# A change to a kernel

A Trainium2 kernel in Tile. Each change is traced through the code before it is run; then its result is given, and at the end why.

## The inputs

From the reference program:

~~~python
D_MODEL = 1024
BATCH = 1
SEQ = 1024
DEPTH = 2
GRID_W = 64
CTX_LEN = 256
Q_BLOCK = 128
ROPE_THETA = 10000.0
EPS = 1e-6
N_MOD = 6
MLA_HEADS = 8
MLA_NOPE = 64
MLA_ROPE = 32
MLA_V = 64
MLA_Q_RANK = 384
MLA_KV_RANK = 256
POOL_WINDOWS = (2, 4, 8, 16)
POOL_WIDTH = 512
POOL_GROUP = POOL_WIDTH // len(POOL_WINDOWS)
MIX0_IN = MLA_Q_RANK + MLA_KV_RANK + MLA_ROPE + POOL_WIDTH
MIX0_OUT = MLA_HEADS * MLA_V + POOL_WIDTH
GQA_HEADS = 8
GQA_KV_HEADS = 2
GQA_HEAD_DIM = 128
GQA_GROUP = GQA_HEADS // GQA_KV_HEADS
GQA_Q_W = GQA_HEADS * GQA_HEAD_DIM
GQA_KV_W = GQA_KV_HEADS * GQA_HEAD_DIM
D_FF = 2816
CONV_W = 3
N_EVEN = (DEPTH + 1) // 2
N_ODD = DEPTH // 2
kernel_name = 'hybrid_mla_pool_gqa_convffn_dit'
_drawn_inputs = setup_inputs
def setup_inputs(seed: int = 0) -> dict:
    key = jax.random.key(seed)
    ks = iter(jax.random.split(key, 32))
    D = D_MODEL
    def normal(shape, scale=1.0):
        return jax.random.normal(next(ks), shape, jnp.float32) * scale
    def gain(shape):
        return 1.0 + 0.05 * normal(shape)
    return {
        'x': normal((BATCH, SEQ, D)),
        'c': normal((BATCH, D)),
        'ctx': normal((BATCH, CTX_LEN, D)),
        'c_ctx': normal((D,)),
        'w_mod': normal((DEPTH, D, N_MOD * D), D ** -0.5),
        'b_mod': normal((DEPTH, N_MOD * D), 0.02),
        'mix0_w_in': normal((N_EVEN, D, MIX0_IN), D ** -0.5),
        'mla_g_q': gain((N_EVEN, MLA_Q_RANK)),
        'mla_w_uq': normal((N_EVEN, MLA_Q_RANK, MLA_HEADS * (MLA_NOPE + MLA_ROPE)), MLA_Q_RANK ** -0.5),
        'mla_g_kv': gain((N_EVEN, MLA_KV_RANK)),
        'mla_w_uk': normal((N_EVEN, MLA_KV_RANK, MLA_HEADS * MLA_NOPE), MLA_KV_RANK ** -0.5),
        'mla_w_uv': normal((N_EVEN, MLA_KV_RANK, MLA_HEADS * MLA_V), MLA_KV_RANK ** -0.5),
        'pool_w': normal((N_EVEN, len(POOL_WINDOWS), POOL_GROUP, POOL_GROUP), POOL_GROUP ** -0.5),
        'pool_scale': gain((N_EVEN, POOL_WIDTH)),
        'mix0_w_out': normal((N_EVEN, MIX0_OUT, D), MIX0_OUT ** -0.5),
        'gqa_w_in': normal((N_ODD, D, GQA_Q_W + 2 * GQA_KV_W), D ** -0.5),
        'gqa_g_q': gain((N_ODD, GQA_HEAD_DIM)),
        'gqa_g_k': gain((N_ODD, GQA_HEAD_DIM)),
        'gqa_w_out': normal((N_ODD, GQA_Q_W, D), GQA_Q_W ** -0.5),
        'ffn_w_up': normal((DEPTH, D, 2 * D_FF), D ** -0.5),
        'ffn_conv_w': normal((DEPTH, CONV_W, D_FF), CONV_W ** -0.5),
        'ffn_conv_b': normal((DEPTH, D_FF), 0.02),
        'ffn_w_down': normal((DEPTH, D_FF, D), D_FF ** -0.5),
        'g_final': gain((D,)),
    }
def setup_inputs(seed=0):
    import zlib
    import numpy as np
    out = dict(_drawn_inputs(seed))
    spreads = {}
    factors = {'ctx': 3.414,
     'mla_g_q': 8.0,
     'mla_g_kv': 5.288,
     'gqa_g_q': 8.0,
     'gqa_g_k': 8.0,
     'ffn_conv_b': 5.111}
    for name, (base, spread) in spreads.items():
        noise = np.random.default_rng([zlib.crc32(name.encode()), seed]).standard_normal(out[name].shape)
        drawn = base * np.exp(spread * noise) if base else spread * noise
        out[name] = __import__('jax').numpy.asarray(drawn.astype(out[name].dtype))
    for name, factor in factors.items():
        out[name] = (out[name] * factor).astype(out[name].dtype)
    return out
~~~

## The kernel

This version passes the check below. Parts that the changes do not touch are left out, as marked.

~~~python
import numpy as np
import concourse.bass as bass
import concourse.tile as tile
from concourse import mybir
F32 = mybir.dt.float32
F32R = mybir.dt.float32r
BF16 = mybir.dt.bfloat16
AF = mybir.ActivationFunctionType
ALU = mybir.AluOpType
AX = mybir.AxisListType
PSUM = bass.MemoryType.PSUM
D = 1024
NLAT = 1024
NCTX = 256
T = NLAT + NCTX
GRID_W = 64
EPS = 1e-6
# ... lines 18 to 23 stand in the diff
def f32(ap):
    return ap.bitcast(F32)
def backbone(tc, a):
    nc = tc.nc
    V, S, P, PE, dma = nc.vector, nc.scalar, nc.gpsimd, nc.tensor, nc.sync
    live = []
    def pool(name, bufs, side, space=None):
        kw = {} if space is None else {"space": space}
        if space is None:
            kw["side"] = side
        cm = tc.tile_pool(name=name, bufs=bufs, reuse_waits="tile", **kw)
        p = cm.__enter__()
        live.append(cm)
        def close():
            live.remove(cm)
            cm.__exit__(None, None, None)
        return p, close
    def mm3(out, pairs, first=True, last=True):
        n = 3 * len(pairs)
        i = 0
        for (wh, wl), (xh, xl) in pairs:
            for w, x in ((wh, xh), (wh, xl), (wl, xh)):
                PE.matmul(out, w, x, start=first and i == 0, stop=last and i == n - 1)
                i += 1
    cpool, _ = pool("const", 1, "left")
    ident = cpool.tile([128, 128], F32, name="ident")
# ... lines 50 to 61 stand in the diff
    V.memset(epst, EPS)
    wpool, _ = pool("w", 1, "left")
    def wsplit(src, n=1024, p=None, tag="w"):
        p = p or wpool
        raw = wpool.tile([128, 1024], F32, name="raw", tag="raw", bufs=2)
        dma.dma_start(raw[:, :n], src)
        hi = p.tile([128, 1024], F32R, name="whi", tag=tag + "h", bufs=2)
        lo = p.tile([128, 1024], F32R, name="wlo", tag=tag + "l", bufs=2)
        P.tensor_scalar(out=hi[:, :n], in0=raw[:, :n], scalar1=1.0, scalar2=0.0, op0=ALU.mult, op1=ALU.add)
        V.tensor_sub(lo[:, :n], raw[:, :n], f32(hi[:, :n]))
        return hi, lo
    def wk(w, k, m0=0, m1=128):
        return tuple(x[:, k * 128 + m0 : k * 128 + m1] for x in w)
    class Tmp:
        def __init__(self, p, **bufs):
            self.p, self.bufs = p, bufs
        def __call__(self, tag, n, dt=F32):
            t = self.p.tile([128, 512], dt, name=tag, tag=tag, bufs=self.bufs[tag])
            return t[:, :n]
        def pair(self, n):
            return self("hi", n, F32R), self("lo", n, F32R)
    def newton(v, ss, n, width, tmp, dst):
        S.activation(v, ss, AF.Identity, scale=1.0 / width, bias=epst[:, 0:1])
        ln = tmp("y", n)
        S.activation(ln, v, AF.Ln)
        S.activation(dst, ln, AF.Exp, scale=-0.5)
        V.tensor_mul(ln, dst, dst)
        V.scalar_tensor_tensor(out=v, in0=ln, scalar=-0.5, in1=v, op0=ALU.mult, op1=ALU.mult)
        V.scalar_tensor_tensor(out=dst, in0=v, scalar=1.5, in1=dst, op0=ALU.add, op1=ALU.mult)
# ... lines 91 to 111 stand in the diff
        PE.matmul(bank, ones, hi, start=True, stop=False)
        PE.matmul(bank, ones, lo, start=False, stop=True)
        newton(acc, bank, n, width, tmp, dst)
    def norm_mod(xs, n, m, first, tmp, psb, dsts):
        r = tmp("r", n)
        rms(xs, n, D, tmp, psb, r)
        for k, (x, (hi, lo)) in enumerate(zip(xs, dsts)):
# ... lines 119 to 149 stand in the diff
    hp, close_hp = pool("h0", 1, "left")
    def alloc_h(p, c, bufs):
        n = CH[c][1]
        if n == 512:
            return [tuple(p.tile([128, 512], F32R, name="h", tag="h", bufs=bufs) for _ in "hl") for _ in range(8)]
        res = []
        for _ in range(4):
            t = [p.tile([128, 2, 256], F32R, name="h", tag="h", bufs=bufs) for _ in "hl"]
            res += [tuple(x[:, j, :] for x in t) for j in (0, 1)]
        return res
    ps, close_ps = pool("psa", 1, None, PSUM)
# ... lines 161 to 167 stand in the diff
        xin[c] = []
        if c == 2:
            for k2 in range(4):
                t = xp.tile([128, 2, 256], F32, name="xin", tag="xin", bufs=4)
                dma.dma_start(t, a["xc"][:, 2 * k2 : 2 * k2 + 2, :])
                xin[c] += [t[:, 0, :], t[:, 1, :]]
        else:
            for k in range(8):
                if k % 2 == 0:
                    t2 = row(k // 2 % 2, name="xin")
                t = t2[:, k % 2 * 512 : k % 2 * 512 + 512]
                dma.dma_start(t, a["xl"][k, :, c0 : c0 + n])
# ... lines 180 to 199 stand in the diff
    d_kr = tc.dram_tile([2, 32, T], F32, name="d_kr")
    d_po = tc.dram_tile([4, 2, 128, T], F32, name="d_po")
    win = {}
    order = [4, 5, 6, 7, 8, 9, 3, 2, 1, 0]
    def getw(i):
# ... lines 205 to 213 stand in the diff
            c0, n = CH[c]
            xs = [raw[i][c] for i in m]
            r = tmp("r", n)
            rms(xs, n, width, tmp, psb, r)
            for i, x in enumerate(xs):
                V.scalar_tensor_tensor(out=x, in0=x, scalar=cols[:, gcol + i : gcol + i + 1], in1=r, op0=ALU.mult, op1=ALU.mult)
                hi, lo = (t[:, c0 : c0 + n] for t in parts[i])
                S.copy(hi, x)
                V.tensor_sub(lo, x, f32(hi))
    def rope_eo(e, o, c, dst, rows, keep):
        c0, n = CH[c]
        if c < 2:
            cs, sn = rt[:rows, 0, c0 : c0 + n], rt[:rows, 1, c0 : c0 + n]
            res = []
            for x, y, op in ((e, o, ALU.subtract), (o, e, ALU.add)):
# ... lines 229 to 231 left out
                P.tensor_tensor(out=r, in0=r, in1=r2, op=op)
                res.append(r)
        else:
            res = [e, o]
        for i, r in enumerate(res):
            hi, lo = (t[:rows] for t in tmp.pair(n))
            S.copy(hi, r)
# ... lines 239 to 244 stand in the diff
            prow = row(0, name="prow")
            P.memset(prow[:, 0:PADL], 0.0)
            P.memset(prow[:, PADL + NLAT : PADC], 0.0)
            P.memset(prow[:, PADC + NCTX : PADW], 0.0)
        if mt in range(4, 9):
            rr = row(mt % 2, name="lr")
            raw[mt] = {c: rr[:, CH[c][0] : CH[c][0] + CH[c][1]] for c in CH}
        for c in (0, 2, 1):
            c0, n = CH[c]
# ... lines 254 to 257 left out
            if mt < 4:
                o = PADL + c0 if c < 2 else PADC
                S.copy(prow[:, o : o + n], b)
            elif mt < 9:
                S.copy(raw[mt][c], b)
            else:
                rope_eo(b[0:32], b[32:64], c, lambda i, z: d_kr[z, 16 * i : 16 * i + 16, c0 : c0 + n], 32, 16)
        if mt == 5:
# ... lines 266 to 274 stand in the diff
            while step < wd:
                h0, h1 = (1, 0) if step == 1 else (step // 2, step // 2)
                nxt = row(1, name="psum")
                if step == 1:
                    P.tensor_add(nxt[:, 1:PADW], prow[:, 0 : PADW - 1], prow[:, 1:PADW])
                    lo_, hi_ = 1, PADW
                else:
                    P.tensor_add(nxt[:, lo_ + h0 : hi_ - h0], cur[:, lo_ : hi_ - 2 * h0], cur[:, lo_ + 2 * h0 : hi_])
                    lo_, hi_ = lo_ + h0, hi_ - h0
                cur, step = nxt, step * 2
            for s0, n in ((PADL, NLAT), (PADC, NCTX)):
                V.tensor_mul(cur[:, s0 : s0 + 8], cur[:, s0 : s0 + 8], edge[:, mt, 0:8])
                V.tensor_mul(cur[:, s0 + n - 8 : s0 + n], cur[:, s0 + n - 8 : s0 + n], edge[:, mt, 8:16])
                V.scalar_tensor_tensor(
# ... lines 289 to 310 stand in the diff
        c0, n = CH[c]
        xs = [tuple(t[:, c0 : c0 + n] for t in cq[k]) for k in range(3)]
        e, o = psb()[:, :n], psb()[:, :n]
# ... lines 314 to 321 stand in the diff
    kb, qb = [kq[0], kq[2]], [kq[1], kq[3]]
    wv = wsplit(a["wuv"])
    for t in range(10):
        t0 = t * 128
        b = psb()
        mm3(b, [((ckv[k][0][:, t0 : t0 + 128], ckv[k][1][:, t0 : t0 + 128]), tuple(x[:, k * 512 : k * 512 + 512] for x in wv)) for k in range(2)])
        b4 = b.rearrange("p (h d) -> p h d", d=64)
        for par in (0, 1):
            hi = vt[t][:, par::2, par * 64 : par * 64 + 64]
            lo = vt[t][:, par::2, 64 - par * 64 : 128 - par * 64]
            S.copy(hi, b4[:, par::2, :])
            V.tensor_sub(lo, b4[:, par::2, :], f32(hi))
    for i in (0, 1):
        for j in (0, 1):
            dma.dma_start(f32(kb[i][j][64:96, :]), d_kr[j])
    close_ps()
# ... lines 338 to 423 stand in the diff
            mm3(st[:, pc : pc + n], [(wk(w, k), tuple(t[:, c0 : c0 + n] for t in cq[k])) for k in range(3)])
        for c, pc in ((2, 1280), (0, 1536), (1, 2048)):
            c0, n = CH[c]
# ... lines 427 to 443 stand in the diff
                return (vt[t][:, h, :],)
            def done(q0, i=i, j=j):
                def f(out):
                    t = ap.tile([128, 256], F32, name="vlo", tag="vlo", bufs=1)
                    d0, s0 = i * 64, 64 - i * 64
                    S.copy(t[d0 : d0 + 64, :], out[s0 : s0 + 64, :])
                    V.tensor_add(al[j][d0 : d0 + 64, q0 : q0 + 256], out[d0 : d0 + 64, :], t[d0 : d0 + 64, :])
                return f
# ... lines 452 to 466 stand in the diff
    HB = 40
    def xs_of(c):
        c0, n = CH[c]
        return [xc[:, k, :] if c == 2 else xl[k][:, c0 : c0 + n] for k in range(8)]
    for k in range(8):
        dma.dma_start(xl[k], a["xl"][k])
    dma.dma_start(xc, a["xc"])
    ps, close_ps = pool("psd", 1, None, PSUM)
    def psb(name="b"):
        return ps.tile([128, 512], F32, name=name, tag="b", bufs=8)
    def project(ws, groups, ops, l):
        jobs = [(g, mt) for g in range(len(groups)) for mt in range(8)]
        got = {}
# ... lines 480 to 483 left out
        for i, (g, mt) in enumerate(jobs):
# ... lines 485 to 494 left out
    A = {}
    for c in (0, 2, 1):
        c0, n = CH[c]
        A[c] = alloc_h(hp, c, HB)
        for k in range(8):
            hi, lo = A[c][k]
            if k < 4:
                src = al[k][:, c0 : c0 + n]
                S.copy(hi, src)
                V.tensor_sub(lo, src, f32(hi))
            else:
                dma.dma_start(f32(hi), d_po[k - 4, 0, :, c0 : c0 + n])
# ... lines 507 to 514 stand in the diff
            for c in ((0, 2), (1,))[g]:
                H[c] = alloc_h(hp, c, HB)
                norm_mod(xs_of(c), CH[c][1], mod[0, 1 if c == 2 else 0], 3, tmp, psb, H[c])
# ... lines 518 to 524 stand in the diff
        def up(f, s):
            if f < NF and (f, s) not in W:
# ... lines 527 to 533 stand in the diff
        mods = list(mods)
        for f in range(NF):
            acts[f] = [row(f % 2, F32R, nm) for nm in ("ah", "al")]
            g = fp.tile([128, 1284], F32, name="g", tag="g", bufs=2)
            for z in (0, 1025) + ((1026, 1283) if 2 in chunks else ()):
                P.memset(g[:, z : z + 1], 0.0)
# ... lines 540 to 550 left out
            def mix(c):
                c0, n = CH[c]
# ... lines 553 to 562 left out
                S.copy(hi, s)
                V.tensor_sub(lo, s, f32(hi))
            if 2 in chunks:
                gate(0); up(f + 1, 0); gate(2); upper(0); upper(2); mix(2)
                down(f)
                gate(1); up(f + 1, 1); upper(1); mix(0); mix(1)
            else:
# ... lines 570 to 580 stand in the diff
                        mm3(b, [(wk(W[e, 2], d), tuple(x[:, c0 : c0 + n] for x in acts[e])) for e in (f - 1, f)])
# ... lines 582 to 593 stand in the diff
    close_xcp()
# ... lines 595 to 600 stand in the diff
    tmp = Tmp(tp, x=1, y=2, z=1, hi=2, lo=2, r=1)
    rc = tp.tile([128, NLAT], F32, name="rc")
    rs = tp.tile([128, NLAT], F32, name="rs")
    dma.dma_start(rc, a["rc"])
    dma.dma_start(rs, a["rs"])
    k1 = [[row(g, F32R, f"k1{g}{h}") for h in "hl"] for g in (0, 1)]
    qtiles = {}
    def q_of(h, c):
        if h < 4:
            return qx[h][:, CH[c][0] : CH[c][0] + CH[c][1]]
        if (h, c) not in qtiles:
            qtiles[h, c] = hp.tile([128, 512], F32, name="q", tag="h", bufs=HB)
        return qtiles[h, c]
    def rope1(b, c, gcol, dst, n):
        c0 = CH[c][0]
        t = tmp("y", n)
        V.scalar_tensor_tensor(out=t, in0=b, scalar=cols[:, gcol : gcol + 1], in1=rc[:, c0 : c0 + n], op0=ALU.mult, op1=ALU.mult)
        for d0 in (0, 64):
            s0 = 64 - d0
            V.scalar_tensor_tensor(
                out=dst[d0 : d0 + 64], in0=b[s0 : s0 + 64], scalar=cols[s0 : s0 + 64, gcol : gcol + 1],
                in1=rs[s0 : s0 + 64, c0 : c0 + n], op0=ALU.mult, op1=ALU.mult,
# ... lines 623 to 629 stand in the diff
    def kpart(g, c):
        c0, n = CH[c]
        b = psb("k")[:, :n]
        mm3(b, [(wk(win[8 + g], k), H[c][k]) for k in range(8)])
        r, t = tmp("r", n), tmp("z", n)
        if c < 2:
            rms([b], n, 128, tmp, psb, r)
            rope1(b, c, G1K, t, n)
            V.tensor_mul(t, t, r)
        else:
            rms([b], n, 128, tmp, psb, r)
            V.scalar_tensor_tensor(out=t, in0=b, scalar=cols[:, G1K : G1K + 1], in1=r, op0=ALU.mult, op1=ALU.mult)
# ... lines 642 to 678 stand in the diff
        b = psb("rt")
# ... lines 680 to 710 stand in the diff
    close_vp()
    ps, close_ps = pool("pse", 1, None, PSUM)
# ... lines 713 to 727 stand in the diff
            H[g] = alloc_h(hp, g, HB)
            norm_mod(xs_of(g), 512, mod[1, 0], 3, tmp, psb, H[g])
    close_n()
    ffn(1, H, (0, 1), ())
    tmp, close_n = norm_pool("n3")
    for c in (0, 1):
        c0, n = CH[c]
        r = tmp("r", n)
        xs = xs_of(c)
# ... lines 737 to 747 left out
def _rope(dim):
    rows = NLAT // GRID_W
# ... lines 750 to 755 left out
def layout(i):
# ... lines 757 to 790 left out
    edge = np.ones((4, 16), np.float32)
# ... lines 792 to 818 left out
~~~

## The check

Each version is built for the chip and then run in the instruction-level simulator with its race detector on. The run must end, and the outputs must be finite and agree with the reference within bounds. A version can fail by a data race, a semaphore race, a deadlock, NaN or inf, wrong values, a read of memory that it has not written, or a refusal by the build. The simulator fills memory that was never written with NaN and refuses most reads of bytes that still belong to an earlier tile. Tile gives a tile its slot at its first write; tiles of one tag take their slots in the order in which the code first writes them, while other ready work may be reordered; a deadlock over slots is found when the kernel is built.

## Change 1, to the kernel above

~~~diff
--- before.py
+++ after.py
@@ -18,6 +18,7 @@
 DFF = 2816
 NF = DFF // 128
 WINDOWS = (2, 4, 8, 16)
+LAG = 4
 CH = {0: (0, 512), 1: (512, 512), 2: (1024, 256)}
 PADL, PADC, PADW = 8, 8 + 1024 + 8, 1024 + 256 + 24
 GQ, GKV, PSC, G1Q, G1K, GFIN, NCOL = 0, 3, 5, 9, 10, 11, 19
@@ -50,12 +51,10 @@
     cols = cpool.tile([128, NCOL], F32, name="cols")
     bmod = cpool.tile([128, 2, 48], F32, name="bmod")
     convw = cpool.tile([128, 2, 4, NF], F32, name="convw")
-    edge = cpool.tile([128, 4, 16], F32, name="edge")
     ones = cpool.tile([128, 128], F32R, name="ones")
     sel = cpool.tile([128, 240], F32R, name="sel")
     epst = cpool.tile([128, 1], F32, name="epst")
     mod = {(l, w): cpool.tile([128, 48], F32, name=f"mod{l}{w}") for l in (0, 1) for w in (0, 1)}
-    rq = cpool.tile([128, 8, 8], F32, name="rq")
     V.memset(f32(ones), 1.0)
     V.memset(f32(sel), 0.0)
     V.memset(f32(sel[:, 112:128]), 1.0)
@@ -91,21 +90,13 @@
     def rms(xs, n, width, tmp, psb, dst):
         bank = psb("ss")[:, :n]
         acc = tmp("x", n)
-        acc2 = tmp("z", n) if len(xs) > 4 else None
         for j, x in enumerate(xs):
             if j == 0:
                 S.activation(acc, x, AF.Square)
-            elif j == 1 and acc2 is not None:
-                S.activation(acc2, x, AF.Square)
             else:
                 sq = tmp("y", n)
                 S.activation(sq, x, AF.Square)
-                if acc2 is not None and j in (3, 5):
-                    P.tensor_add(acc2, acc2, sq)
-                else:
-                    V.tensor_add(acc, acc, sq)
-        if acc2 is not None:
-            V.tensor_add(acc, acc, acc2)
+                (V if j >= len(xs) - 2 else P).tensor_add(acc, acc, sq)
         hi, lo = tmp.pair(n)
         S.copy(hi, acc)
         V.tensor_sub(lo, acc, f32(hi))
@@ -119,31 +110,51 @@
             sh = m[:, first * 8 + k : first * 8 + k + 1]
             sc = m[:, first * 8 + 8 + k : first * 8 + 9 + k]
             t = tmp("y", n)
-            V.scalar_tensor_tensor(out=t, in0=x, scalar=sc, in1=r, op0=ALU.mult, op1=ALU.mult)
-            S.activation(hi, t, AF.Identity, bias=sh)
-            V.scalar_tensor_tensor(out=lo, in0=t, scalar=sh, in1=f32(hi), op0=ALU.add, op1=ALU.subtract)
+            if k % 2 == 0:
+                V.scalar_tensor_tensor(out=t, in0=x, scalar=sc, in1=r, op0=ALU.mult, op1=ALU.mult)
+                S.activation(hi, t, AF.Identity, bias=sh)
+                V.scalar_tensor_tensor(out=lo, in0=t, scalar=sh, in1=f32(hi), op0=ALU.add, op1=ALU.subtract)
+            else:
+                P.tensor_mul(t, x, r)
+                P.tensor_scalar(out=t, in0=t, scalar1=sc, scalar2=sh, op0=ALU.mult, op1=ALU.add)
+                S.copy(hi, t)
+                V.tensor_sub(lo, t, f32(hi))
     rowp, _ = pool("row", 1, "left")
     def row(which, dt=F32, name="row"):
         return rowp.tile([128, PADW], dt, name=name, tag=f"row{which}", bufs=2)
-    modp, close_modp = pool("modp", 1, "right")
-    silc = [modp.tile([128, D], F32, name=f"silc{w}") for w in (0, 1)]
-    wmp, close_wmp = pool("wm", 1, "right")
-    for w in (0, 1):
-        dma.dma_start(silc[w], a["cvec"][w].partition_broadcast(128))
-        S.activation(silc[w], silc[w], AF.Silu)
     dma.dma_start(bmod, a["bmod"])
-    def mod_cols(p, l, n, k, whos):
-        wm = p.tile([128, D], F32, name="wm", tag="wm", bufs=2)
-        junk = p.tile([128, D], BF16, name="junk", tag="junk", bufs=1)
+    def tables(name):
+        tc.keep_in_program_order(S.preload_act_table_set(name))
+    def open_mod(name):
+        p, close = pool(name, 1, "right")
+        tables("silu_and_others")
+        sil = []
+        for w in (0, 1):
+            t = p.tile([128, D], F32, name=f"silc{w}")
+            dma.dma_start(t, a["cvec"][w].partition_broadcast(128))
+            S.activation(t, t, AF.Silu)
+            sil.append(t)
+        return p, sil, close
+    def mod_cols(l, n, k, whos):
         i = n * 8 + k
+        if i % 3 == 2:
+            wm = modp.tile([128, D], F32, name="wm", tag="wm", bufs=1)
+        else:
+            wm = wpool.tile([128, D], F32, name="wm", tag="raw", bufs=2)
         dma.dma_start(wm, a["wmod"][l, i])
         for j, w in enumerate(whos):
+            if j == len(whos) - 1:
+                out = wm
+            else:
+                out = modp.tile([128, D], BF16, name="junk", tag="junk", bufs=1)
             V.tensor_tensor_reduce(
-                out=wm if j == len(whos) - 1 else junk, in0=wm, in1=silc[w], op0=ALU.mult, op1=ALU.add,
+                out=out, in0=wm, in1=silc[w], op0=ALU.mult, op1=ALU.add,
                 scale=1.0, scalar=bmod[:, l, i : i + 1], accum_out=mod[l, w][:, i : i + 1],
             )
             if n in (1, 4):
                 P.tensor_scalar(out=mod[l, w][:, i : i + 1], in0=mod[l, w][:, i : i + 1], scalar1=1.0, scalar2=1.0, op0=ALU.mult, op1=ALU.add)
+    modp, silc, close_modp = open_mod("mod0")
+    tables("natural_log_exp_and_others")
     cqp, close_cqp = pool("cqp", 1, "left")
     cq = [[cqp.tile([128, T], F32R, name=f"cq{i}{h}") for h in "hl"] for i in range(3)]
     ckv = [[cqp.tile([128, T], F32R, name=f"ckv{i}{h}") for h in "hl"] for i in range(2)]
@@ -161,7 +172,7 @@
     def psb(name="b"):
         return ps.tile([128, 512], F32, name=name, tag="b", bufs=8)
     xp, close_xp = pool("xin", 1, "right")
-    tmp = Tmp(xp, x=1, z=1, y=3, hi=1, lo=1, r=1)
+    tmp = Tmp(xp, x=2, y=4, hi=1, lo=1, r=1)
     xin = {}
     for c in (0, 2, 1):
         c0, n = CH[c]
@@ -180,20 +191,25 @@
                 xin[c].append(t)
         if c == 0:
             for k in range(8):
-                mod_cols(wmp, 0, 0, k, (0, 1))
-                mod_cols(wmp, 0, 1, k, (0, 1))
+                mod_cols(0, 0, k, (0,))
+                mod_cols(0, 1, k, (0,))
                 if k == 0:
                     dma.dma_start(cols, a["cols"])
                     dma.dma_start(ident, a["ident"])
                     dma.dma_start(convw, a["convw"])
-                    dma.dma_start(edge, a["edge"])
     H = {}
     for c in (0, 2, 1):
         H[c] = alloc_h(hp, c, 40)
+        if c == 2:
+            for k in range(8):
+                mod_cols(0, 0, k, (1,))
+                mod_cols(0, 1, k, (1,))
         norm_mod(xin[c], CH[c][1], mod[0, 1 if c == 2 else 0], 0, tmp, psb, H[c])
     close_xp()
     tp, close_tp = pool("ta", 1, "right")
     tmp = Tmp(tp, x=2, y=2, hi=2, lo=2, r=1)
+    edge = tp.tile([128, 4, 16], F32, name="edge")
+    dma.dma_start(edge, a["edge"])
     rt = tp.tile([128, 2, NLAT], F32, name="rt")
     dma.dma_start(rt, a["rt"])
     d_qr = tc.dram_tile([4, 128, T], F32, name="d_qr")
@@ -205,9 +221,15 @@
         if i < len(order) and order[i] not in win:
             win[order[i]] = wsplit(a["win0"][order[i]])
     getw(0)
-    mods = [(0, n, k) for n in (3, 4, 2, 5) for k in range(8)]
+    mods = [(0, n, k) for n in (2, 3) for k in range(8)]
     raw = {}
-    pw = None
+    ph = tp.tile([128, 512], F32R, name="ph")
+    pl = tp.tile([128, 512], F32R, name="pl")
+    praw = wpool.tile([128, 1024], F32, name="raw", tag="raw", bufs=2)
+    dma.dma_start(praw[:, :512], a["pw"])
+    P.tensor_scalar(out=ph, in0=praw[:, :512], scalar1=1.0, scalar2=0.0, op0=ALU.mult, op1=ALU.add)
+    V.tensor_sub(pl, praw[:, :512], f32(ph))
+    pools = []
     d_parts = {}
     def lowrank(m, parts, width, gcol):
         for c in (0, 2, 1):
@@ -239,6 +261,21 @@
             V.tensor_sub(lo, r, f32(hi))
             dma.dma_start(dst(i, 0), f32(hi[:keep]))
             dma.dma_start(dst(i, 1), f32(lo[:keep]))
+    def pool_out(g, d):
+        for c in (0, 2, 1):
+            c0, n = CH[c]
+            o = PADL + c0 if c < 2 else PADC
+            b = psb()[:, :n]
+            hi, lo = tmp.pair(n)
+            S.copy(hi, d[:, o : o + n])
+            V.tensor_sub(lo, d[:, o : o + n], f32(hi))
+            mm3(b, [(wk((ph, pl), g), (hi, lo))])
+            hi, lo = tmp.pair(n)
+            sc = cols[:, PSC + g : PSC + g + 1]
+            S.activation(hi, b, AF.Identity, scale=sc)
+            V.scalar_tensor_tensor(out=lo, in0=b, scalar=sc, in1=f32(hi), op0=ALU.mult, op1=ALU.subtract)
+            dma.dma_start(d_po[g, 0, :, c0 : c0 + n], f32(hi))
+            dma.dma_start(d_po[g, 1, :, c0 : c0 + n], f32(lo))
     for idx, mt in enumerate(order):
         w = win[mt]
         if mt < 4:
@@ -266,9 +303,9 @@
             lowrank((4, 5), ckv, 256, GKV)
         if mt == 8:
             lowrank((6, 7, 8), cq, 384, GQ)
-        for _ in range(4):
+        for _ in range(2):
             if mods:
-                mod_cols(wmp, *mods.pop(0), (0, 1))
+                mod_cols(*mods.pop(0), (0, 1))
         if mt < 4:
             wd = WINDOWS[mt]
             cur, step = prow, 1
@@ -289,22 +326,9 @@
                     out=cur[:, s0 : s0 + n], in0=cur[:, s0 : s0 + n], scalar=1.0 / wd, in1=prow[:, s0 : s0 + n],
                     op0=ALU.mult, op1=ALU.subtract,
                 )
-            if pw is None:
-                pw = wsplit(a["pw"], 512)
-            for c in (0, 2, 1):
-                c0, n = CH[c]
-                o = PADL + c0 if c < 2 else PADC
-                b = psb()[:, :n]
-                hi, lo = tmp.pair(n)
-                S.copy(hi, cur[:, o : o + n])
-                V.tensor_sub(lo, cur[:, o : o + n], f32(hi))
-                mm3(b, [(wk(pw, mt), (hi, lo))])
-                hi, lo = tmp.pair(n)
-                sc = cols[:, PSC + mt : PSC + mt + 1]
-                S.activation(hi, b, AF.Identity, scale=sc)
-                V.scalar_tensor_tensor(out=lo, in0=b, scalar=sc, in1=f32(hi), op0=ALU.mult, op1=ALU.subtract)
-                dma.dma_start(d_po[mt, 0, :, c0 : c0 + n], f32(hi))
-                dma.dma_start(d_po[mt, 1, :, c0 : c0 + n], f32(lo))
+            pools.append((mt, cur))
+        if len(pools) > 1:
+            pool_out(*pools.pop(0))
     close_hp()
     we, wo = wsplit(a["weo"][0], 384), wsplit(a["weo"][1], 384)
     for c in (0, 2, 1):
@@ -314,8 +338,9 @@
         mm3(e, [(wk(we, k), xs[k]) for k in range(3)])
         mm3(o, [(wk(wo, k), xs[k]) for k in range(3)])
         rope_eo(e, o, c, lambda i, z: d_qr[2 * i + z, :, c0 : c0 + n], 128, 128)
+    pool_out(*pools.pop(0))
     close_tp()
-    close_wmp()
+    close_modp()
     ap, close_ap = pool("att0", 1, "right")
     vt = [ap.tile([128, 8, 128], F32R, name=f"v{t}") for t in range(10)]
     kq = [[ap.tile([128, T], F32R, name=f"{x}{i}{h}") for h in "hl"] for i in (0, 1) for x in "kq"]
@@ -338,86 +363,100 @@
     al = [row(j % 2, name=f"al{j}") for j in range(4)]
     psS, close_psS = pool("psS", 1, None, PSUM)
     class Attn:
-        def __init__(self, p, psp, half):
-            self.p, self.ps, self.half, self.pend = p, psp, half, None
-        def scores(self, qh, ql, kh, kl, q0, spans, sc):
+        def __init__(self, p, psp, half, lag):
+            self.p, self.ps, self.half, self.lag = p, psp, half, lag
+            self.slot, self.units, self.late = 0, [], None
+        def stage(self, qh, ql, kh, kl, q0, steps, sc, *weigh):
             st = self.ps.tile([128, 2560], F32, name="S", tag="S", bufs=1)
-            late = []
-            rows = []
-            for i, (base, pieces) in enumerate(spans):
-                tot = sum(w for _, _, w in pieces)
-                rows.append((i, base, tot))
-                for j, (pc, kc, w) in enumerate(pieces):
+            mx = [self.p.tile([128, 4], F32, name="mx", tag="mx", bufs=6) for _ in (0, 1)]
+            got = [0, 0]
+            probs = []
+            for pieces, maxima in steps:
+                for i, pc, kc, w in pieces:
                     qs = slice(q0 + i * 128, q0 + i * 128 + 128)
                     o = st[:, pc : pc + w]
                     PE.matmul(o, qh[:, qs], kh[:, kc : kc + w], start=True, stop=False)
                     PE.matmul(o, qh[:, qs], kl[:, kc : kc + w], start=False, stop=False)
                     PE.matmul(o, ql[:, qs], kh[:, kc : kc + w], start=False, stop=True)
-                    yield
-                    if i == 1 and j == 0:
-                        self.soft(st, rows[0], sc)
-                if i == 1:
-                    self.soft(st, rows[1], sc)
-        def soft(self, st, r, sc):
-            i, base, tot = r
-            s = st[:, base : base + tot]
-            mx = self.p.tile([128, 1], F32, name="mx", tag="mx", bufs=8)
-            V.reduce_max(mx, s, axis=AX.X)
-            scale, neg = sc(i)
-            V.tensor_scalar(out=mx, in0=mx, scalar1=neg, scalar2=-1.0 if neg is scale else 1.0, op0=ALU.mult, op1=ALU.mult)
-            pr = self.p.tile([128, T], F32, name="p", tag="p", bufs=4)
-            sm = self.p.tile([128, 1], F32, name="sm", tag="sm", bufs=8)
-            S.activation(pr[:, :tot], s, AF.Exp, scale=scale, bias=mx[:, 0:1], accum_out=sm[:, 0:1])
+                for i, pc, w, row in maxima:
+                    V.reduce_max(mx[i][:, got[i] : got[i] + 1], st[:, pc : pc + w], axis=AX.X)
+                    got[i] += 1
+                    if row:
+                        probs.append(self.soft(st[:, row[0] : row[1]], mx[i], got[i], *sc(i)))
+                self.slot += 1
+                if self.units and self.units[0][0] <= self.slot:
+                    self.unit()
+            self.weigh(probs, *weigh)
+        def soft(self, s, mx, pieces, scale, neg):
+            nb = mx[:, 2:3]
+            if pieces == 2:
+                V.tensor_scalar(out=nb, in0=mx[:, 0:1], scalar1=mx[:, 1:2], scalar2=neg, op0=ALU.max, op1=ALU.mult)
+            else:
+                V.tensor_scalar(out=nb, in0=mx[:, 0:1], scalar1=neg, scalar2=1.0, op0=ALU.mult, op1=ALU.mult)
+            n = s.shape[-1]
+            if n == T:
+                pr = self.p.tile([128, T], F32, name="p", tag="p", bufs=5)
+            else:
+                pr = self.p.tile([128, n], F32, name="pc", tag="pc", bufs=2)
+            sm = self.p.tile([128, 1], F32, name="sm", tag="sm", bufs=6)
+            S.activation(pr, s, AF.Exp, scale=scale, bias=nb, accum_out=sm[:, 0:1])
             V.reciprocal(sm, sm)
-            P.tensor_scalar(out=pr[:, :tot], in0=pr[:, :tot], scalar1=sm[:, 0:1], scalar2=1.0, op0=ALU.mult, op1=ALU.mult)
-            self.cur.append(pr)
+            P.tensor_scalar(out=pr, in0=pr, scalar1=sm[:, 0:1], scalar2=1.0, op0=ALU.mult, op1=ALU.mult)
+            return pr
         def weigh(self, probs, kts, pos, pv, done):
-            out = self.ps.tile([128, 256], F32, name="pv", tag="pv", bufs=1)
+            out = []
             n = len(kts)
-            todo = []
             for u in range(0, n, 2):
-                tb = self.ps.tile([128, 512], F32, name="T", tag="T", bufs=2)
-                for j in (0, 1):
-                    for i in (0, 1):
-                        c = pos(i, kts[u + j])
-                        PE.transpose(tb[:, (2 * j + i) * 128 : (2 * j + i) * 128 + 128], probs[i][:, c : c + 128], ident)
-                hi = self.half("th")
-                lo = self.half("tl")
-                S.copy(hi, tb)
-                V.tensor_sub(lo, tb, f32(hi))
-                todo.append((u, hi, lo))
-                yield
-                if len(todo) > 1:
-                    self.pvmm(out, pv, kts, *todo.pop(0), n)
-            while todo:
-                self.pvmm(out, pv, kts, *todo.pop(0), n)
-                yield
-            done(out)
-        def pvmm(self, out, pv, kts, u, hi, lo, n):
-            for j in (0, 1):
-                t = kts[u + j]
-                ms = pv(t)
-                h, l = hi[:, j * 256 : j * 256 + 256], lo[:, j * 256 : j * 256 + 256]
-                ops = [(ms[0], h), (ms[0], l)] + ([(ms[1], h)] if len(ms) > 1 else [])
-                for x, (st, mv) in enumerate(ops):
-                    PE.matmul(out, st, mv, start=(u + j == 0 and x == 0), stop=(u + j == n - 1 and x == len(ops) - 1))
-        def stage(self, sc_args, w_args):
-            self.cur = []
-            ga = self.scores(*sc_args) if sc_args else iter(())
-            gb = self.weigh(*self.pend) if self.pend else iter(())
-            la = lb = True
-            while la or lb:
-                la = la and next(ga, 0) is None
-                lb = lb and next(gb, 0) is None
-            self.pend = (self.cur,) + w_args if sc_args else None
-    LAT = ((0, ((0, 0, 512), (512, 512, 512), (1024, 1024, 256))), (1280, ((1280, 1024, 256), (1536, 0, 512), (2048, 512, 512))))
-    CTX = ((0, ((0, 1024, 256),)), (512, ((512, 1024, 256),)))
+                def first(u=u):
+                    if u == 0:
+                        out.append(self.ps.tile([128, 256], F32, name="pv", tag="pv", bufs=1))
+                    tb = self.ps.tile([128, 512], F32, name="T", tag="T", bufs=2)
+                    for j in (0, 1):
+                        for i in (0, 1):
+                            c = pos(i, kts[u + j])
+                            PE.transpose(tb[:, (2 * j + i) * 128 : (2 * j + i) * 128 + 128], probs[i][:, c : c + 128], ident)
+                    hi, lo = self.half("th"), self.half("tl")
+                    S.copy(hi, tb)
+                    V.tensor_sub(lo, tb, f32(hi))
+                    def second():
+                        for j in (0, 1):
+                            ms = pv(kts[u + j])
+                            h, l = hi[:, j * 256 : j * 256 + 256], lo[:, j * 256 : j * 256 + 256]
+                            ops = [(ms[0], h), (ms[0], l)] + ([(ms[1], h)] if len(ms) > 1 else [])
+                            for x, (st, mv) in enumerate(ops):
+                                PE.matmul(out[0], st, mv, start=(u + j == 0 and x == 0), stop=(u + j == n - 1 and x == len(ops) - 1))
+                        if u + 2 == n:
+                            done(out[0])
+                    return second
+                self.units.append((self.slot + self.lag, first))
+        def unit(self):
+            late = self.units.pop(0)[1]()
+            if self.late:
+                self.late()
+            self.late = late
+        def flush(self):
+            while self.units:
+                self.unit()
+            if self.late:
+                self.late()
+            self.late = None
+    LAT = (
+        ([(0, 0, 0, 512)], []),
+        ([(0, 512, 512, 512)], [(0, 0, 1024, None)]),
+        ([(0, 1024, 1024, 256), (1, 1280, 1024, 256)], [(0, 1024, 256, (0, 1280))]),
+        ([(1, 1536, 0, 512)], [(1, 1280, 768, None)]),
+        ([(1, 2048, 512, 512)], [(1, 2048, 512, (1280, 2560))]),
+    )
+    CTX = (([(0, 0, 1024, 256), (1, 512, 1024, 256)], [(0, 0, 256, (0, 256)), (1, 512, 256, (512, 768))]),)
     def lat_pos(i, t):
         return t * 128 if i == 0 else (256 + t * 128 if t < 8 else (t - 8) * 128)
-    at = Attn(ap, psS, lambda name: ap.tile([128, 512], F32R, name=name, tag=name, bufs=2))
+    at = Attn(ap, psS, lambda name: ap.tile([128, 512], F32R, name=name, tag=name, bufs=2), LAG)
     SC0 = 96 ** -0.5
+    wqk = {0: wsplit(a["wqk"][0], 640)}
+    in_order = tc.manual_schedule(engines={mybir.EngineType.PE})
+    in_order.__enter__()
     for j in range(4):
-        w = wsplit(a["wqk"][j], 640)
+        w = wqk.pop(j)
         st = psS.tile([128, 2560], F32, name="S", tag="S", bufs=1)
         for c, pc in ((0, 0), (1, 512), (2, 1024)):
             c0, n = CH[c]
@@ -427,17 +466,24 @@
             mm3(st[:, pc : pc + n], [(wk(w, 3 + k), tuple(t[:, c0 : c0 + n] for t in ckv[k])) for k in range(2)])
         for i in (0, 1):
             src = st[i * 64 : i * 64 + 64]
+            h = 2 * j + i
+            for z in (0, 1):
+                dma.dma_start(f32(qb[i][z][64:80, :]), d_qr[z, h * 16 : h * 16 + 16, :])
+                dma.dma_start(f32(qb[i][z][80:96, :]), d_qr[2 + z, h * 16 : h * 16 + 16, :])
             hi, lo = qb[i]
             S.copy(hi[0:64, :], src[:, 0:1280])
             V.tensor_sub(lo[0:64, :], src[:, 0:1280], f32(hi[0:64, :]))
+            if at.units:
+                at.unit()
             hi, lo = kb[i]
             for d0, s0, n in ((1024, 1280, 256), (0, 1536, 1024)):
                 S.copy(hi[0:64, d0 : d0 + n], src[:, s0 : s0 + n])
                 V.tensor_sub(lo[0:64, d0 : d0 + n], src[:, s0 : s0 + n], f32(hi[0:64, d0 : d0 + n]))
-            h = 2 * j + i
-            for z in (0, 1):
-                dma.dma_start(f32(qb[i][z][64:80, :]), d_qr[z, h * 16 : h * 16 + 16, :])
-                dma.dma_start(f32(qb[i][z][80:96, :]), d_qr[2 + z, h * 16 : h * 16 + 16, :])
+            if at.units:
+                at.unit()
+        at.flush()
+        if j < 3:
+            wqk[j + 1] = wsplit(a["wqk"][j + 1], 640)
         for i in (0, 1):
             h = 2 * j + i
             def pv(t, h=h):
@@ -452,15 +498,18 @@
             ops = tuple(x[0:96, :] for x in qb[i] + kb[i])
             for q0 in (1024, 0, 256, 512, 768):
                 if q0 == 1024:
-                    at.stage(ops + (q0, CTX, lambda i: (SC0, SC0)), ((8, 9), lambda i, t: (t - 8) * 128, pv, done(q0)))
+                    at.stage(*ops, q0, CTX, lambda i: (SC0, -SC0), (8, 9), lambda i, t: (t - 8) * 128, pv, done(q0))
                 else:
-                    at.stage(ops + (q0, LAT, lambda i: (SC0, SC0)), (tuple(range(10)), lat_pos, pv, done(q0)))
-    at.stage(None, None)
+                    at.stage(*ops, q0, LAT, lambda i: (SC0, -SC0), tuple(range(10)), lat_pos, pv, done(q0))
+    at.flush()
+    in_order.__exit__(None, None, None)
     close_psS()
     close_ap()
     close_cqp()
     xlp, _ = pool("x", 1, "left")
     xl = [xlp.tile([128, NLAT], F32, name=f"x{k}") for k in range(8)]
+    modp, silc, close_modp = open_mod("mod1")
+    tables("natural_log_exp_and_others")
     xcp, close_xcp = pool("xc", 1, "right")
     xc = xcp.tile([128, 8, NCTX], F32, name="xc")
     hp, close_hp = pool("h", 1, "left")
@@ -507,8 +556,10 @@
                 dma.dma_start(f32(lo), d_po[k - 4, 1, :, c0 : c0 + n])
     def norm_pool(name):
         np_, close = pool(name, 1, "right")
-        return Tmp(np_, x=2, z=2, y=4, hi=2, lo=2, r=2), close
+        return Tmp(np_, x=2, y=2, hi=1, lo=1, r=1), close
     tmp, close_n = norm_pool("n0")
+    for k in range(8):
+        mod_cols(0, 4, k, (0, 1))
     H = {}
     for g, mt in project(a["wout0"], ((0, 2), (1,)), A, 0):
         if mt == 7:
@@ -518,7 +569,7 @@
     close_n()
     def ffn(l, H, chunks, mods):
         fp, close_fp = pool(f"ffn{l}", 1, "right")
-        order = [c for c in (0, 2, 1) if c in chunks]
+        dp, close_dp = pool(f"dn{l}", 1, "right")
         width = 1284 if 2 in chunks else 1026
         G0 = {0: 1, 1: 513, 2: 1027}
         W = {}
@@ -527,7 +578,7 @@
                 W[f, s] = wsplit(a["wup"][l, 2 * f + s])
         def down(f):
             if (f, 2) not in W:
-                W[f, 2] = wsplit(a["wdn"][l, f], p=fp, tag="dn")
+                W[f, 2] = wsplit(a["wdn"][l, f], p=dp, tag="dn")
         up(0, 0)
         up(0, 1)
         acts = {}
@@ -570,11 +621,11 @@
                 gate(0); up(f + 1, 0); gate(1); upper(0); mix(0)
                 down(f)
                 up(f + 1, 1); upper(1); mix(1)
-            for _ in range(3):
+            for _ in range(4):
                 if mods:
-                    mod_cols(fp, *mods.pop(0))
+                    mod_cols(*mods.pop(0))
             if f % 2 == 1:
-                for c in order:
+                for c in chunks:
                     c0, n = CH[c]
                     for d in range(8):
                         b = psb("d")[:, :n]
@@ -582,12 +633,14 @@
                         x = xs_of(c)[d]
                         m = mod[l, 1 if c == 2 else 0]
                         V.scalar_tensor_tensor(out=x, in0=b, scalar=m[:, 40 + d : 41 + d], in1=x, op0=ALU.mult, op1=ALU.add)
+        close_dp()
         close_fp()
-    mods1 = [(1, n, k, (0, 1) if n < 2 else (0,)) for n in (0, 1, 2, 3, 4, 5) for k in range(8)]
+        tables("natural_log_exp_and_others")
+    mods1 = [(0, 5, k, (0, 1)) for k in range(8)] + [(1, n, k, (0, 1) if n < 2 else (0,)) for n in range(6) for k in range(8)]
     ffn(0, H, (0, 1, 2), mods1)
     tmp, close_n = norm_pool("n1")
     H = {}
-    for c in (0, 2, 1):
+    for c in (0, 1, 2):
         H[c] = alloc_h(hp, c, HB)
         norm_mod(xs_of(c), CH[c][1], mod[1, 1 if c == 2 else 0], 0, tmp, psb, H[c])
     close_n()
@@ -595,6 +648,7 @@
     close_modp()
     vp, close_vp = pool("v1", 1, "right")
     v1 = [[vp.tile([128, 256], F32R, name=f"v1{t}{h}") for h in "hl"] for t in range(10)]
+    rq, nrq = (vp.tile([128, 8, 8], F32, name=n) for n in ("rq", "nrq"))
     qlp, close_qlp = pool("q1", 1, "right")
     qx = [qlp.tile([128, NLAT], F32, name=f"q1{h}") for h in range(4)]
     tp, close_tp = pool("tb", 1, "right")
@@ -623,7 +677,7 @@
             )
         P.tensor_add(dst, dst, t)
     win = {}
-    order = [8, 9] + list(range(8))
+    order = [0, 1, 8, 9, 2, 3, 4, 5, 6, 7]
     def getw(i):
         if i < len(order) and order[i] not in win:
             win[order[i]] = wsplit(a["win1"][order[i]])
@@ -642,37 +696,45 @@
         hi, lo = (x[:, c0 : c0 + n] for x in k1[g])
         S.copy(hi, t)
         V.tensor_sub(lo, t, f32(hi))
+    ssq = {c: psb("ssq") for c in (0, 1)}
+    def qpart(h, c):
+        b = psb("q")
+        mm3(b, [(wk(win[h], k), H[c][k]) for k in range(8)])
+        sq, (hi, lo) = tmp("y", 512), tmp.pair(512)
+        S.activation(sq, b, AF.Square)
+        P.tensor_scalar(out=hi, in0=sq, scalar1=1.0, scalar2=0.0, op0=ALU.mult, op1=ALU.add)
+        V.tensor_sub(lo, sq, f32(hi))
+        st = sel[:, 112 - 16 * h : 240 - 16 * h]
+        PE.matmul(ssq[c], st, hi, start=h == 0, stop=False)
+        PE.matmul(ssq[c], st, lo, start=False, stop=h == 7)
+        rope1(b, c, G1Q, q_of(h, c), 512)
     getw(0)
     getw(1)
-    for c in (0, 2, 1):
-        for g in (0, 1):
-            kpart(g, c)
-    wv = [wsplit(a["wv1"][i]) for i in (0, 1)]
-    for t in (0, 1, 2, 3, 8, 9, 4, 5, 6, 7):
-        c = 2 if t > 7 else t // 4
+    qpart(0, 0)
+    qpart(1, 0)
+    qpart(0, 1)
+    getw(2)
+    qpart(1, 1)
+    getw(3)
+    for c in (0, 1, 2):
+        kpart(0, c)
+    wv = [wsplit(a["wv1"][0])]
+    for c in (0, 1, 2):
+        kpart(1, c)
+    wv.append(wsplit(a["wv1"][1]))
+    for t in range(10):
+        c = t // 4
         t0 = t * 128 - CH[c][0]
         b = psb("v")[:, :256]
         mm3(b, [(tuple(x[:, t0 : t0 + 128] for x in H[c][k]), tuple(x[:, (k % 4) * 256 : (k % 4) * 256 + 256] for x in wv[k // 4])) for k in range(8)])
         hi, lo = v1[t]
         S.copy(hi, b)
         V.tensor_sub(lo, b, f32(hi))
-    ssq = {c: psb("ssq") for c in (0, 1)}
-    getw(2)
-    for h in range(8):
-        for c in (0, 1):
-            n = 512
-            b = psb("q")
-            mm3(b, [(wk(win[h], k), H[c][k]) for k in range(8)])
-            if c == 0:
-                getw(h + 3)
-            sq, (hi, lo) = tmp("y", n), tmp.pair(n)
-            S.activation(sq, b, AF.Square)
-            P.tensor_scalar(out=hi, in0=sq, scalar1=1.0, scalar2=0.0, op0=ALU.mult, op1=ALU.add)
-            V.tensor_sub(lo, sq, f32(hi))
-            st = sel[:, 112 - 16 * h : 240 - 16 * h]
-            PE.matmul(ssq[c], st, hi, start=h == 0, stop=False)
-            PE.matmul(ssq[c], st, lo, start=False, stop=h == 7)
-            rope1(b, c, G1Q, q_of(h, c), n)
+    getw(4)
+    for h in range(2, 8):
+        qpart(h, 0)
+        getw(h + 3)
+        qpart(h, 1)
     for c in (0, 1):
         r = tmp("r", 512)
         newton(tmp("x", 512), ssq[c], 512, 128, tmp, r)
@@ -680,31 +742,43 @@
         for i in range(4):
             PE.transpose(b[:, i * 128 : i * 128 + 128], r[:, i * 128 : i * 128 + 128], ident)
         S.activation(rq[:, 4 * c : 4 * c + 4, :], b.rearrange("p (i h z) -> p i h z", i=4, z=16)[:, :, :, 0], AF.Copy, scale=128 ** -0.5)
+        P.tensor_scalar(out=nrq[:, 4 * c : 4 * c + 4, :], in0=rq[:, 4 * c : 4 * c + 4, :], scalar1=-1.0, scalar2=1.0, op0=ALU.mult, op1=ALU.mult)
     close_ps()
     close_tp()
     ap, close_ap = pool("att1", 1, "right")
     psS, close_psS = pool("psS1", 1, None, PSUM)
     def half(name):
         return hp.tile([128, 512], F32R, name=name, tag="h", bufs=HB)
-    at = Attn(ap, psS, half)
-    ot = {(h, c): hp.tile([128, 512], F32, name="o", tag="h", bufs=HB) for h in range(8) for c in (0, 1)}
-    for h in range(8):
-        g = h // 4
+    at = Attn(ap, psS, half, LAG)
+    A = {c: [None] * 8 for c in (0, 1)}
+    def qsplit(h):
         qp = [wpool.tile([128, NLAT], F32R, name=f"q{z}", tag=f"w{z}", bufs=2) for z in "hl"]
         for c in (0, 1):
             hi, lo = (x[:, 512 * c : 512 * c + 512] for x in qp)
             P.tensor_scalar(out=hi, in0=q_of(h, c), scalar1=1.0, scalar2=0.0, op0=ALU.mult, op1=ALU.add)
             V.tensor_sub(lo, q_of(h, c), f32(hi))
-            for q0 in (512 * c, 512 * c + 256):
-                def done(out, h=h, q0=q0):
-                    S.copy(ot[h, q0 // 512][:, q0 % 512 : q0 % 512 + 256], out)
-                def pv(t, g=g):
-                    return tuple(x[:, g * 128 : g * 128 + 128] for x in v1[t])
-                def sc(i, h=h, q0=q0):
-                    s = rq[:, q0 // 128 + i, h : h + 1]
-                    return s, s
-                at.stage((hi, lo, k1[g][0], k1[g][1], q0 % 512, LAT, sc), (tuple(range(10)), lat_pos, pv, done))
-    at.stage(None, None)
+        return qp
+    qs = {0: qsplit(0)}
+    in_order = tc.manual_schedule(engines={mybir.EngineType.PE})
+    in_order.__enter__()
+    for h in range(8):
+        g = h // 4
+        for q0 in (0, 256, 512, 768):
+            if q0 == 512 and h < 7:
+                qs[h + 1] = qsplit(h + 1)
+            def done(out, h=h, c=q0 // 512, o=q0 % 512):
+                if A[c][h] is None:
+                    A[c][h] = (half("oh"), half("ol"))
+                hi, lo = (x[:, o : o + 256] for x in A[c][h])
+                S.copy(hi, out)
+                V.tensor_sub(lo, out, f32(hi))
+            def pv(t, g=g):
+                return tuple(x[:, g * 128 : g * 128 + 128] for x in v1[t])
+            def sc(i, h=h, t=q0 // 128):
+                return rq[:, t + i, h : h + 1], nrq[:, t + i, h : h + 1]
+            at.stage(*qs[h], *k1[g], q0, LAT, sc, tuple(range(10)), lat_pos, pv, done)
+    at.flush()
+    in_order.__exit__(None, None, None)
     close_psS()
     close_ap()
     close_qlp()
@@ -713,15 +787,6 @@
     def psb(name="b"):
         return ps.tile([128, 512], F32, name=name, tag="b", bufs=8)
     tmp, close_n = norm_pool("n2")
-    A = {}
-    for c in (0, 1):
-        A[c] = []
-        for h in range(8):
-            hi = hp.tile([128, 512], F32R, name="oh", tag="h", bufs=HB)
-            lo = hp.tile([128, 512], F32R, name="ol", tag="h", bufs=HB)
-            S.copy(hi, ot[h, c])
-            V.tensor_sub(lo, ot[h, c], f32(hi))
-            A[c].append((hi, lo))
     H = {}
     for g, mt in project(a["wout1"], ((0,), (1,)), A, 1):
         if mt == 7:
~~~

### Trace

1. Hunks in order.
- Const: `edge` and `rq` leave `cpool` (256 B each per partition); `LAG = 4` is added.
- `rms`: `acc2`/`z` goes, and early adds move to `P`. `norm_mod`: odd `k` goes through `P`.
- Modulation: `open_mod` holds `silc`, `wm` (bufs 1) and `junk`. Two of three weight tiles use `wpool` tag `raw`.
- Xin: `x=2, y=4`, with `mod_cols` split by `who`.
- Pool branch: `ph`/`pl` in `tp`, and `pool_out` delayed by one `mt`.
- `Attn` is rewritten: S 5 banks, T 2, pv 1, `p` bufs 5, `pc` bufs 2, units delayed by `LAG`, PE in program order.
- Layer 0 loop: `wqk` prefetch, earlier `d_qr` DMAs.
- `norm_pool` shrinks; `ffn` gets pool `dp` and 4 mods per trip.
- Layer 1: new q/k/v order, `nrq`, `qsplit`, outputs written directly as `oh`/`ol`.

2. Does SBUF still hold everything? Left during "ta": const 3968 + w 24576 + row 20864 + cqp 51200 + h 81920 = 182528. Right: mod0 14336 + tmp 18432 + edge 256 + rt 8192 + ph/pl 4096, total 227840. The old sum there is 183040 + 8192 + 10240 + 18432 + 8192 = 228096, which passes. The Trainium skill gives about 208 KiB usable after descriptor scratch, but the passing build already uses more, so that figure does not bind here and 228096 is known to fit.

3. Attention 0: 100608 left. `ap` is vt 40960 + kq 40960 + p 25600 + pc 2048 + th/tl 8192 + vlo 1024 + about 384. Total 219776; the old version also carried `silc` and reached about 221440. "tb": 164096 + v1 20480 + rq/nrq 512 + q1 16384 + 26624 = 228096, exactly the old sum. Attention 1: 164096 + 20992 + 16384 + 25600 + 384 = 227456. The FFN sheds 4096 B of modulation buffers and 512 B of constants. All stay at or below the proven figure.

4. Can `row1`, bufs 2, deadlock? `pools.append((mt, cur))` keeps `cur` of mt=3 live while mt=2 builds three `psum` tiles. The first takes the other slot; the second reads the first and needs mt=3's slot, freed only by `pool_out(3)`, which stands later in the code. `pool_out(3)` depends on `cur(3)`, `ph`, `pl`, `cols`, a `b` bank and hi/lo slots. The `b` tiles ahead of it in tag order are mt=2's projection, evacuated to `prow` independently of the chain. Earlier hi/lo users are complete too. So it is ready work and may be scheduled before the blocked add; PE is not in manual order here. mt=1 repeats this with two tiles, and mt=0 needs one. The last `pool_out` comes before `close_tp()` and `close_ps()`. The cycle does not close, though this rests on reordering.

5. Are modulation columns written before use? c=0 has n=0,1 for who 0; who 1 precedes `norm_mod` of c=2. n=2,3 make 16 jobs, two per trip over ten trips. n=4 precedes `project`. n=5 gives four jobs at f=0 and four at f=1, all before the f=1 `down` reads `m[:, 40 + d]`. The 48 layer-1 jobs fit in the remaining 20 × 4 calls. `open_mod("mod1")` rebinds `modp` and `silc`, which the closure reads. Right-side closing order is dp, fp, xc, mod1: stack order holds.

6. Does PE program order block on `p`? Units of a LAT stage get threshold slot+4. With ctx at slot 1, Lat1 covers 2–6 (threshold 10), Lat2 7–11 pops two of Lat1, Lat3 12–14 pops the other three. Lat3's row 0 `soft` runs at its third step, before that pop: live tiles are two + two + one = 5, equal to bufs. Row 1 at step five needs Lat1's slot, whose transposes were issued at step three. At the head boundary, Lat3's last unit pops at slot 24 and Lat4's at 29, both before the tile that reuses them. `pc`: the first ctx unit pops at slot 5, before ctx of `i=1`; `flush()` clears each `j`.

7. Do pv, T and th/tl cycle? `unit()` issues the new transposes, then the previous `second()`. pv of the next stage is first written only in its own `second()`, after `done` of the previous one was emitted. T has two slots; in attention 0 th/tl likewise. The S tile's next writer waits for the row 1 `Exp`, whose inputs come from earlier matmuls. Closed.

8. PSUM flags: in bank 2, columns 1024–1280 (row 0) finish before row 1's `start=True` at 1280. The Trainium skill says a first matmul clears bits over the bank, not data; row 0's group is complete, so nothing is lost. `ssq` accumulators own whole banks from h=0 to h=7, leaving six others.

9. Maxima: row 0 covers 1024 + 256, row 1 covers 768 + 512, each with two entries combined by `max`; ctx has one. `nb` is neg × max, with neg `-SC0` or `nrq`. Columns 0 to 2 of `mx` are written before being read.

10. Layer 1 weights: `order` gives `order[h + 2] = h` for h≥2, and each `getw` follows the last read of the slot it needs. H takes 40 slots; `q` tiles of heads 4–7 need 8, freed by H[2] after t=8,9. In attention, 32 A tiles at the end leave 8 for th/tl. `qsplit(h+1)` reuses h-1's `wh`/`wl`.

11. Engine legality: new `P` operands (`x`, `r`, `t`, `acc`, `sq`, `rq` among them) are all SBUF, so the skill's bar on GpSimd touching PSUM is respected. Whether the omitted final lines use `tmp("z")` cannot be seen.

12. Nothing found forces a failure. The riskiest access is mt=2's second `row1` tile, closed by `pool_out(*pools.pop(0))` being independent ready work; next is `p` at bufs=5, exactly enough. The forecast is a pass, with a slot deadlock as the main residual risk.

Verdict before the run: it passes the check (chance of passing: 77 in 100).

### Result

The version passed the check.

## Why change 1 passed

A near version deadlocked:

~~~text
DeadlockException: Deadlock detected!
Tile wm_6353 (needed by I-6354, InstDMACopy from kernel.py::144) is waiting for a slot of tag 'raw' of pool 'w' (bufs=2); all of that tag's slots are held by raw_4275, wm_6346.
Tile whi_4277 (needed by I-4279, InstTensorScalarPtr from kernel.py::69) is waiting for a slot of tag 'wh' of pool 'w' (bufs=2); all of that tag's slots are held by whi_2277, whi_3277.
Tile S_2666 (needed by I-2669, InstMatmult from kernel.py::378) is waiting for a slot of tag 'S' (without tag= or offset=, a tile's tag is its name) of pool 'psS' (bufs=1); all of that tag's slots are held by S_2630.
[cut]
~~~

From that version to this one:

~~~diff
--- before.py
+++ after.py
@@ -395,5 +395,8 @@
                 V.tensor_scalar(out=nb, in0=mx[:, 0:1], scalar1=neg, scalar2=1.0, op0=ALU.mult, op1=ALU.mult)
             n = s.shape[-1]
-            pr = self.p.tile([128, T], F32, name="p", tag="p", bufs=5)[:, :n]
+            if n == T:
+                pr = self.p.tile([128, T], F32, name="p", tag="p", bufs=5)
+            else:
+                pr = self.p.tile([128, n], F32, name="pc", tag="pc", bufs=2)
             sm = self.p.tile([128, 1], F32, name="sm", tag="sm", bufs=6)
             S.activation(pr, s, AF.Exp, scale=scale, bias=nb, accum_out=sm[:, 0:1])
~~~

The tightest place is tag `p` where the second head of a pair begins. PE runs in program order there, and `S` has one slot; a probability tile stays live until its transposes, its last readers, have run.

Counting slots from a pair's start: the fourth latent stage ends at slot 21, with only two of the third stage's five units popped. Its units pop at 20 to 24, so both `p` tiles of the third stage and both of the fourth are live. The context stage at slot 22 then runs `soft` twice before its own pop.

In the near version those two tiles also had tag `p`: 2 + 2 + 2 = 6 against `bufs=5`. The second `Exp` cannot be placed, so the context stage's `S` is not released. The next `S` matmul waits for it, and the third stage's last transposes stand behind that matmul on PE.

The message shows this link: S_2666 waits while S_2630 holds the only slot. That these are the context stage's tile and its successor is likely; the `p` line is cut, and the `raw` and `wh` waits are likely downstream.

`tag="pc", bufs=2` gives the context its own two slots, whose earlier unit popped at slot 5. Latent stages alone peak at 2 + 2 + 1 = 5. The rule comes from the code and the message.

On a chip. No chip run of this version is shown, and a pass in the simulator leaves that open.

The trace in hindsight. The forecast was right. Step 6 decided it: 5 live `p` tiles against 5 slots, pops at 24 and 29 at the head boundary, and `pc` freed at slot 5 all recount correctly. It did not add that context tiles in tag `p` would make 6, and step 12 ranked the `row1` chain above this place. The pass settles step 4's doubt: the build found an order in which `pool_out` frees mt=3's slot. Step 11 left `tmp("z")` in omitted lines open; the pass shows no refusal there.

To carry over. When consumption is delayed by a fixed lag behind an in-order PE queue, count live tiles per tag at the boundary between stages of different lengths, not only in the steady state; a short stage can claim two slots before the older stage's transposes have issued.
